# A change to a kernel

A Trainium2 kernel in raw Bass. Each change is traced through the code before it is run; then its result is given, and at the end why.

## The inputs

From the reference program:

~~~python
D_MODEL = 1024
BATCH = 1
SEQ = 512
DEPTH = 2
N_HEADS = 8
Q_LORA = 256
KV_LORA = 128
QK_NOPE = 64
QK_ROPE = 32
QK_DIM = QK_NOPE + QK_ROPE
V_DIM = 64
ATTN_WIDTH = N_HEADS * V_DIM
ROPE_THETA = 10000.0
Q_BLOCK = 128
D_SSM = 512
GROUP_CH = 16
N_GROUPS = D_SSM // GROUP_CH
STATE = 64
DT_MIN = 0.001
DT_MAX = 0.1
D_FF = ((8 * D_MODEL + 3 * 256 - 1) // (3 * 256)) * 256
IN_COLS = Q_LORA + KV_LORA + QK_ROPE + D_SSM + 2 * D_MODEL
EPS = 1e-6
kernel_name = "mla_s5_gated_hybrid_encoder"
_drawn_inputs = setup_inputs
def setup_inputs(seed: int = 0) -> dict:
    key = jax.random.key(seed)
    ks = jax.random.split(key, 32)
    def nrm(k, shape, fan_in):
        return jax.random.normal(k, shape, jnp.float32) * (fan_in ** -0.5)
    def gain(k, shape):
        return 1.0 + 0.02 * jax.random.normal(k, shape, jnp.float32)
    L = DEPTH
    n_idx = jnp.arange(STATE, dtype=jnp.float32)
    lam_re = -0.5 + 0.01 * jax.random.normal(ks[15], (L, 2, N_GROUPS, STATE), jnp.float32)
    lam_im = math.pi * n_idx + 0.01 * jax.random.normal(ks[16], (L, 2, N_GROUPS, STATE), jnp.float32)
    log_dt = jax.random.uniform(ks[17], (L, 2, N_GROUPS), jnp.float32,
                                minval=math.log(DT_MIN), maxval=math.log(DT_MAX))
    return {
        "x": jax.random.normal(ks[0], (BATCH, SEQ, D_MODEL), jnp.float32),
        "norm1_g": gain(ks[1], (L, D_MODEL)),
        "w_in": nrm(ks[2], (L, D_MODEL, IN_COLS), D_MODEL),
        "q_lat_g": gain(ks[3], (L, Q_LORA)),
        "w_uq": nrm(ks[4], (L, Q_LORA, N_HEADS * QK_DIM), Q_LORA),
        "kv_lat_g": gain(ks[5], (L, KV_LORA)),
        "w_uk": nrm(ks[6], (L, KV_LORA, N_HEADS * QK_NOPE), KV_LORA),
        "w_uv": nrm(ks[7], (L, KV_LORA, N_HEADS * V_DIM), KV_LORA),
        "q_norm_g": gain(ks[8], (L, QK_DIM)),
        "k_norm_g": gain(ks[9], (L, QK_DIM)),
        "w_attn_up": nrm(ks[10], (L, ATTN_WIDTH, D_MODEL), ATTN_WIDTH),
        "ssm_lam_re": lam_re,
        "ssm_lam_im": lam_im,
        "ssm_log_dt": log_dt,
        "ssm_b_re": nrm(ks[11], (L, 2, N_GROUPS, STATE, GROUP_CH), 2 * GROUP_CH),
        "ssm_b_im": nrm(ks[12], (L, 2, N_GROUPS, STATE, GROUP_CH), 2 * GROUP_CH),
        "ssm_c_re": nrm(ks[13], (L, 2, N_GROUPS, GROUP_CH, STATE), 2 * STATE),
        "ssm_c_im": nrm(ks[14], (L, 2, N_GROUPS, GROUP_CH, STATE), 2 * STATE),
        "ssm_d": jax.random.normal(ks[18], (L, D_SSM), jnp.float32),
        "w_glu": nrm(ks[19], (L, D_SSM, 2 * D_MODEL), D_SSM),
        "w_o": nrm(ks[20], (L, D_MODEL, D_MODEL), D_MODEL),
        "norm2_g": gain(ks[21], (L, D_MODEL)),
        "w_ffn_gate": nrm(ks[22], (L, D_MODEL, D_FF), D_MODEL),
        "w_ffn_up": nrm(ks[23], (L, D_MODEL, D_FF), D_MODEL),
        "w_ffn_down": nrm(ks[24], (L, D_FF, D_MODEL), D_FF),
    }
def setup_inputs(seed=0):
    import zlib
    import numpy as np
    out = dict(_drawn_inputs(seed))
    spreads = {}
    factors = {'norm1_g': 7.756,
     'q_lat_g': 8.0,
     'kv_lat_g': 8.0,
     'q_norm_g': 8.0,
     'k_norm_g': 8.0,
     'ssm_lam_re': 8.0,
     'ssm_b_re': 3.269,
     'ssm_b_im': 3.287,
     'ssm_c_re': 3.261,
     'ssm_c_im': 3.247,
     'norm2_g': 2.679}
    for name, (base, spread) in spreads.items():
        noise = np.random.default_rng([zlib.crc32(name.encode()), seed]).standard_normal(out[name].shape)
        drawn = base * np.exp(spread * noise) if base else spread * noise
        out[name] = jnp.asarray(drawn.astype(out[name].dtype))
    for name, factor in factors.items():
        out[name] = (out[name] * factor).astype(out[name].dtype)
    return out
~~~

## The kernel

This version passes the check below. Parts that the changes do not touch are left out, as marked.

~~~python
from contextlib import ExitStack
import numpy as np
import concourse.bass as bass
from concourse import mybir
ALU = mybir.AluOpType
ACT = mybir.ActivationFunctionType
AX = mybir.AxisListType
F32 = mybir.dt.float32
F32R = mybir.dt.float32r
P = 128
D_MODEL, SEQ, DEPTH = 1024, 512, 2
HEADS, QK, NOPE, ROPE, VD = 8, 96, 64, 32, 64
# ... lines 13 to 17 left out
KT = D_MODEL // P
# ... lines 19 to 27 left out
BLOCKS = D_SSM // P
# ... lines 29 to 67 left out
def build(nc, xT, stream, gcols, gqk, grows, dskip, params, cmat, rope, ident_in, out):
    with ExitStack() as ctx:
# ... lines 70 to 155 left out
        S = r.take("S", [P, 2, C8, NCH])
# ... lines 157 to 203 left out
        of = RS
# ... lines 205 to 252 left out
        u_taken = sem("u_taken")
        u_sent = sem("u_sent")
        lat_copied = sem("lat_copied")
        lat_sq = sem("lat_sq")
        lat_rms = sem("lat_rms")
# ... lines 258 to 277 left out
        y_done = sem("y_done")
# ... lines 279 to 345 left out
        def _(sp):
# ... lines 347 to 377 left out
            def load_input(b):
                sp.wait_ge(in_stored[b], 16)
                sp.dma_start(InT[b][:].rearrange("p r c q -> p (r c q)"), in_scr[0, b]).then_inc(v_loaded[b], 16)
                sp.wait_ge(u_sent, 16 * (b + 1))
# ... lines 382 to 498 left out
        def _(act):
# ... lines 500 to 600 left out
            def load_u(l, b):
                act.wait_ge(u_sent, 64 * l + 16 * (b + 1))
                act.dma_start(U[b % 2][:].rearrange("p g k -> p (g k)"),
                              u_scr[b].rearrange("s (c g) k -> (s c) (g k)", g=BG)).then_inc(v_loaded[b % 2], 16)
            def load_block(l, b):
                load_maps(l, b)
                load_taps(l, b)
                load_u(l, b)
            def output_y(l, b):
                act.wait_ge(y_done, BLOCKS * l + b + 1)
                if BLOCKS * l + b:
                    act.wait_ge(y_sent, 16 * (BLOCKS * l + b))
                copy(Yt[:].rearrange("p (q g k) -> p g q k", g=2, k=NCH),
                     ps[:, 6:8, 0:PG * NCH].rearrange("p g (q k) -> p g q k", k=NCH)).then_inc(y_copied, 1)
                if b + 2 < BLOCKS:
                    load_u(l, b + 2)
                    load_maps(l, b + 2)
                    load_taps(l, b + 2)
                act.wait_ge(y_copied, BLOCKS * l + b + 1)
                act.dma_start(y_scr[b].rearrange("s (c g) k -> (s c) (g k)", g=BG), Yt[:]).then_inc(y_sent, 16)
            def turned_latents(l, c):
                act.wait_ge(latT_ps, LC * l + c + 1)
                at = GCOLS * l + 2 * KT + c
                copy(latTh[:, c, :], ps[:, LAT_BANK[l][c], :], scale=gcol[:, at:at + 1]).then_inc(latTh_ready, 1)
            def prepare(l, at):
                if at == 0:
                    load_gains(l)
                    load_params(l)
                if at == 1:
                    step_sizes(l)
                if at == 2:
                    trigs(l)
                    scaled_gain(l)
                if at == PREP_AT[0] - 1:
                    store_turns(l)
                for b, first in enumerate(PREP_AT):
                    if at == first + 3:
                        input_map(l, b, 0, 2)
                    if at == first + 4:
                        input_map(l, b, 1, 2)
                        store_input_map(l, b)
                        store_cp(l, b)
                    if at == first + 5:
                        taps(l, b)
                    if at == first + 7:
                        store_taps(l, b)
            for l in range(0, DEPTH):
                if l == 0:
                    act.wait_ge(col_loaded, 16)
                    for k in range(KT):
                        squared_x(l, k)
                        if k == 4:
                            step_sizes(0)
                        if k == 5:
                            gain_slab(1)
                    gain_slab(2)
                    trigs(0)
                    load_gains(0)
                    act.wait_ge(const_set, 1)
                    scaled_gain(0)
                else:
                    split(l, S_U + AHEAD)
                    split(l, S_LAT)
                act.wait_ge(stat_ready, 2 * l + 1)
                act.activation(RS[:], ps[:, 4, :], ACT.Sqrt, bias=eps[:], scale=1.0 / D_MODEL).then_inc(rms_ready, 1)
                if l:
                    act.wait_ge(slab_done, RING + SLABS * l)
                    act.wait_ge(xg_ready, KT * l + KT)
                    load_maps(l, 0)
                    load_taps(l, 0)
                    load_maps(l, 1)
                    load_taps(l, 1)
                for j in range(4):
                    if l == 0:
                        gain_slab(3 + j)
                    elif j < 3:
# ... lines 677 to 688 stand in the diff
                act.wait_ge(rcol_ready, l + 1)
                for t in range(TT):
                    copy(LZ[:, t, :], ps[:, 4 + t, 0:LAT], scale=rscol[:, t:t + 1]).then_inc(lat_copied, 1)
                if l:
                    split(l, S_LAT + AHEAD + 3)
                act.drain()
                for t in range(TT):
                    act.activation(ps[:, 4 + t, 0:Q_LORA], LZ[:, t, 0:Q_LORA], ACT.Square, accum_out=lst[:, 0, t:t + 1])
                    act.activation(ps[:, 4 + t, Q_LORA:LC * P], LZ[:, t, Q_LORA:LC * P], ACT.Square,
                                   accum_out=lst[:, 1, t:t + 1])
                    act.activation(ps[:, 4 + t, LC * P:LAT], LZ[:, t, LC * P:LAT], ACT.Square,
                                   accum_out=kss[:, t:t + 1])
# ... lines 701 to 708 stand in the diff
                if l == 0:
                    def turned_map(b):
                        input_map(0, b, 0, 4)
                        input_map(0, b, 1, 6)
                    gain_slab(10)
                    taps(0, 0)
                    gate_out(0)
                    turned_map(0)
                    gain_slab(11)
                    gate_out(1)
                    gain_slab(12)
                    turned_map(1)
                    gate_out(2)
                    gain_slab(13)
                    taps(0, 1)
                    gate_out(3)
                    for k in range(0, 4):
                        normed_x(0, k)
                    gain_slab(14)
                    turned_map(2)
                    gain_slab(15)
                    taps(0, 2)
                    gate_out(4)
                    gate_out(5)
                    gain_slab(16)
                    for k in range(4, KT):
                        normed_x(0, k)
                    turned_map(3)
                    split(0, S_GATE + 9)
                    gate_out(6)
                    split(0, S_GATE + 10)
                    taps(0, 3)
                    gate_out(7)
                    split(0, S_GATE + 11)
                    split(0, S_GATE + 12)
                    gate_out(8)
                    gate_out(9)
                    split(0, S_GATE + 13)
                    output_y(0, 0)
                    split(0, S_GATE + 14)
                    gate_out(10)
                    gate_out(11)
                    split(0, S_GATE + 15)
                    output_y(0, 1)
                    split(0, S_ATT)
                    gate_out(12)
                    split(0, S_ATT + 1)
                    gate_out(13)
                    split(0, S_ATT + 2)
                    output_y(0, 2)
                    turned_latents(0, 0)
                    turned_latents(0, 1)
                    gate_out(14)
                    turned_latents(0, 2)
                    gate_out(15)
                    output_y(0, 3)
# ... lines 765 to 778 stand in the diff
                    gate_out(2 * KT - 2)
                    gate_out(2 * KT - 1)
                split(l, S_ATT + AHEAD)
                def raw(i):
                    act.wait_ge(qkv_ps, PAIRS * TT * l + i + 1)
                    copy(qkv[i // TT][:, i % TT, :], ps[:, qkv_bank(i), 0:QKV]).then_inc(qkv_copied, 1)
                def root(first, last):
                    act.wait_ge(qk_ss, PAIRS * l + last)
                    act.activation(ast[:, first:last], ast[:, first:last], ACT.Sqrt, bias=eps[:], scale=1.0 / QK).then_inc(qk_rms, 1)
                def v_high(hp):
                    if hp >= 2:
                        act.wait_ge(pv_done, 4 * (PAIRS * l + hp - 1))
                    elif hp:
                        act.wait_ge(k_normed, PAIRS * l + 1)
                        act.wait_ge(q_ready, PAIRS * l + 1)
                        act.wait_ge(v_ready, PAIRS * l + 1)
                    copy(vh[hp % 2][:], qkv[hp][:, :, QKC:QKV]).then_inc(vh_ready, 1)
                def turned(hp, i):
                    n = PAIRS * l + hp
                    c, bank = (TURN if hp else TURN_FIRST)[i]
                    act.wait_ge(qkT_ps, 4 * n + i + 1)
                    copy(qkTh[hp % 2][:, c, :], ps[0:QK, bank, :], scale=gcol2[:, c // 2:c // 2 + 1]).then_inc(qkTh_ready, 1)
                def scales(hp):
                    n = PAIRS * l + hp
                    act.wait_ge(r_ps, n + 1)
                    if hp:
                        act.wait_ge(o_scaled, 2 * n)
                    else:
                        act.wait_ge(q_ready, n + 1)
                        act.wait_ge(v_ready, n + 1)
                    copy(Rn[:], ps[:, 6, :]).then_inc(r_copied, 1)
                def output(hp):
                    n = PAIRS * l + hp
                    act.wait_ge(o_scaled, 2 * n + 2)
                    copy(oTh[:, hp, :], of[:]).then_inc(oh_ready, 1)
                def squared(i):
                    hp, t = i // TT, i % TT
                    if hp == 3:
                        act.wait_ge(qk_ss, PAIRS * l + 2)
                    act.activation(qks[1][:, t, :], ps[:, qkv_bank(i), 0:QKC], ACT.Square).then_inc(qk_sqa, 1)
                for i in range(PAIRS * TT):
                    raw(i)
                    if i // TT % 2:
                        squared(i)
                    if i == 8:
                        root(0, 2)
                        v_high(0)
                for i in range(4):
                    turned(0, i)
                for a in range(STEPS + 2):
                    hp, u = a // UNITS, a % UNITS
                    at = STEPS * l + a
                    if 2 <= a < STEPS + 2:
                        v = a - 2
                        act.wait_ge(pT_ps, at - 1)
                        if v >= 4 and v % 2 == 0:
                            act.wait_ge(pv_done, 4 * PAIRS * l + v // 2 - 1)
                        copy(pTh[:, v // 2 % 2, :, v % 2 * P:(v % 2 + 1) * P],
                             ps[:, 2 + v % 2, :].rearrange("p (t q) -> p t q", q=P)).then_inc(pTh_ready, 1)
                    if a < STEPS:
                        e = a % DEEP
                        act.wait_ge(max_ready, at + 1)
                        if a >= DEEP:
                            act.wait_ge(pT_ps, at - 2)
                        if hp >= 2 and u == 0:
                            act.wait_ge(prc_ready, PAIRS * l + hp - 1)
                        act.activation(prob[e][:], ps[:, a % 2, :], ACT.Exp, bias=nmx[:, e:e + 1],
                                       accum_out=psm[:, hp % 2, u:u + 1]).then_inc(exp_ready, 1)
                    if a == 4:
                        root(2, PAIRS)
                    if a < STEPS and hp + 1 < PAIRS:
                        if u in (4, 6):
                            turned(hp + 1, u - 4)
                            turned(hp + 1, u - 3)
                        if u == 7:
                            v_high(hp + 1)
# ... lines 855 to 920 left out
        def _(dve):
# ... lines 922 to 1120 left out
            for l in range(0, DEPTH):
# ... lines 1122 to 1130 left out
                            last.then_inc(first_ready, 1)
                    last.then_inc(raw_ready, 1)
                    for k in range(KT):
                        summed_x(l, k)
                    angles(0)
                    scales(0)
                dve.wait_ge(rms_ready, 2 * l + 1)
                dve.reciprocal(RS[:], RS[:]).then_inc(rs_ready, 1)
                dve.drain()
                for j in range(4):
                    dve.wait_ge(slab_done, RING + SLABS * l + S_U + j + 1)
                    if j:
                        dve.wait_ge(u_sent, 64 * l + 16 * j)
                    tt(uT[:].rearrange("p s k -> p k s"), ps[:, j, :].rearrange("p (k s) -> p k s", s=CHUNK),
                       RS[:].rearrange("p (k s) -> p k s", s=CHUNK), MUL).then_inc(u_taken, 1)
                    if j == 2:
                        dve.wait_ge(rcol_ps, l + 1)
                        cp(rscol[:], ps[:, 0, 0::P]).then_inc(rcol_ready, 1)
                    if l == 0:
                        if j == 0:
                            powers(0)
                        if j == 1:
                            input_matrix(0)
                        if j == 2:
                            ordered_powers(0)
                            input_powers(0, 0, 0)
                def gate(g):
                    dve.wait_ge(slab_done, RING + SLABS * l + S_GATE + g + 1)
                    tt(gates[:, g, :], ps[:, g % 2, :], RS[:], MUL).then_inc(gate_free, 1)
                def latents():
                    dve.wait_ge(lat_rms, l + 1)
                    dve.reciprocal(lst[:], lst[:])
                    kr = LZ[:, :, LC * P:LAT]
                    tt(kr, kr, grow[:, 1:2, :].broadcast_to([P, TT, ROPE]), MUL)
                    dve.drain()
                    for t in range(TT):
                        ts(LZ[:, t, 0:Q_LORA], LZ[:, t, 0:Q_LORA], lst[:, 0, t:t + 1], None, MUL)
                        ts(LZ[:, t, Q_LORA:LC * P], LZ[:, t, Q_LORA:LC * P], lst[:, 1, t:t + 1], None, MUL)
                    k1_, k2_ = LZ[:, :, LC * P:LC * P + HALF], LZ[:, :, LC * P + HALF:LAT]
                    cos, sin = csb[:, 0, :, :], csb[:, 1, :, :]
                    for o, a, b in ((0, k1_, cos), (1, k2_, sin), (2, k2_, cos), (3, k1_, sin)):
                        tt(krt[:, o, :, :], a, b, MUL)
                    dve.drain()
                    tt(KR[:, :, 0:HALF], krt[:, 0, :, :], krt[:, 1, :, :], SUB)
                    tt(KR[:, :, HALF:ROPE], krt[:, 2, :, :], krt[:, 3, :, :], ADD)
                    for o, trig, g in ((0, cos, 0), (1, sin, 1), (2, cos, 1), (3, sin, 0)):
                        tt(ctab[:, o, :, :], trig, grow[:, 0:1, g * HALF:(g + 1) * HALF].broadcast_to([P, TT, HALF]), MUL)
                    dve.drain().then_inc(latn_ready, 1)
                def states(b):
                    i = b % 2
                    TR = turns_of(CPTR[i])
                    done = BLOCKS * l + b
                    cp(dec[:], rdec[:, l, C8 * b:C8 * b + C8][:, :, None].broadcast_to([P, C8, NCH]))
                    dve.drain()
                    dve.memset(dec[:, :, 0], 0.0)
                    dve.wait_ge(ctd_loaded[i], 16 * (2 * l + b // 2 + 1))
                    dve.wait_ge(v_ps, done + 1)
                    T0, T1 = (TR[:, r].rearrange("p c k -> p (c k)") for r in range(2))
                    tt(RV[:, 0, :], ps[:, V_BANK[l], :], T0, MUL)
                    tt(RV[:, 1, :], ps[:, V_BANK[l] + 1, :], T0, MUL)
                    tt(RT[:, 0, :], ps[:, V_BANK[l] + 1, :], T1, MUL)
                    tt(RT[:, 1, :], ps[:, V_BANK[l], :], T1, MUL).then_inc(v_taken, 1)
                    dve.drain()
                    tt(RV[:, 0, :], RV[:, 0, :], RT[:, 0, :], ADD)
                    tt(RV[:, 1, :], RV[:, 1, :], RT[:, 1, :], SUB)
                    dve.drain()
                    for r in range(2):
                        dve.tensor_tensor_scan(RT[:, r, :], dec[:].rearrange("p c k -> p (c k)"), RV[:, r, :], 0.0, MUL, ADD)
                    dve.drain()
                    tt(RV[:, 0, :], RT[:, 0, :], T0, MUL)
                    tt(RV[:, 1, :], RT[:, 1, :], T0, MUL)
                    dve.drain()
                    tt(RT[:, 0, :], RT[:, 0, :], T1, MUL)
                    tt(RT[:, 1, :], RT[:, 1, :], T1, MUL)
                    dve.drain()
# ... lines 1206 to 1211 stand in the diff
                        a, b_ = (w.rearrange("p (c k) -> p c k", k=NCH) for w in (RV[:, r, :], RT[:, 1 - r, :]))
                        tt(S[:, r, 0::2, 1:NCH], a[:, 0::2, 0:NCH - 1], b_[:, 0::2, 0:NCH - 1], op)
                        last = tt(S[:, r, 1::2, 0:NCH - 1], a[:, 1::2, NCH - 2::-1], b_[:, 1::2, NCH - 2::-1], op)
                    last.then_inc(s_ready, 1)
                    dve.drain()
                def turned_latents(c):
                    dve.wait_ge(latTh_ready, LC * l + c + 1)
                    at = GCOLS * l + 2 * KT + c
                    stt(latTl[:, c, :], ps[:, LAT_BANK[l][c], :], gcol[:, at:at + 1], latTh[:, c, :].bitcast(F32), MUL, SUB)\
                        .then_inc(latT_ready, 1)
                def remainder(n):
                    s = n % RING
                    dve.wait_ge(wh_ready, n + 1 - RAW)
                    dve.wait_ge(slab_done, n + 1)
                    tt(wl[:, s, :], stage[:, (n - RAW) % STAGES, :], wh[:, s, :].bitcast(F32), SUB).then_inc(wl_ready, 1)
                if l == 0:
                    input_powers(0, 0, 1)
                    output_powers(0, 0, 0)
                    output_powers(0, 0, 1)
                    turns(0, (1, 2, 4, 8))
                    input_powers(0, 1, 0)
                    gate(0)
                    input_powers(0, 1, 1)
                    output_powers(0, 1, 0)
                    latents()
                    gate(1)
                    direct_taps(0, 0)
                    output_powers(0, 1, 1)
                    gate(2)
                    input_powers(0, 2, 0)
                    input_powers(0, 2, 1)
                    gate(3)
                    turns(0, (16,))
                    output_powers(0, 2, 0)
                    direct_taps(0, 1)
                    output_powers(0, 2, 1)
                    gate(4)
                    input_powers(0, 3, 0)
                    gate(5)
                    input_powers(0, 3, 1)
                    turns(0, (32,))
                    gate(6)
                    output_powers(0, 3, 0)
                    direct_taps(0, 2)
                    output_powers(0, 3, 1)
                    gate(7)
                    remainder(S_GATE + 9)
                    remainder(S_GATE + 10)
                    for k in range(KT):
# ... lines 1261 to 1267 stand in the diff
                    remainder(S_GATE + 11)
                    remainder(S_GATE + 12)
                    states(1)
                    gate(10)
                    remainder(S_GATE + 13)
                    gate(11)
                    remainder(S_GATE + 14)
                    remainder(S_GATE + 15)
                    dve.wait_ge(in_stored[1], 32)
                    gate(12)
                    states(2)
                    gate(13)
                    states(3)
                    gate(14)
                    for c in range(LC):
                        turned_latents(c)
                    gate(15)
                else:
                    states(0)
                    gate(0)
                    latents()
                    gate(1)
                    states(1)
# ... lines 1291 to 1299 stand in the diff
                    turned_latents(2)
                    for g in range(9, 2 * KT):
                        gate(g)
                def squares(hp):
                    for t in range(TT):
                        i = hp * TT + t
                        o = ps[:, qkv_bank(i), 0:QKC]
                        dve.wait_ge(qkv_copied, PAIRS * TT * l + i + 1)
                        tt(qks[0][:, t, :], o, qkv[hp][:, t, 0:QKC], MUL).then_inc(qk_sq, 1)
                    dve.drain()
                def sums(hp):
                    q = qks[hp % 2]
                    if hp % 2:
                        dve.wait_ge(qk_sqa, 8 * l + 4 * (hp // 2 + 1))
                    dve.tensor_reduce(ast[:, hp, 0, :], q[:, :, 0:2 * QK].rearrange("p t (h q) -> p t h q", h=2),
                                      AX.X, ADD)
                    dve.tensor_reduce(ast[:, hp, 1, :], q[:, :, 2 * QK:QKC].rearrange("p t (h q) -> p t h q", h=2),
                                      AX.X, ADD)
                    dve.drain()
                    k2 = ast[:, hp, 1, :].rearrange("p (t h) -> p t h", h=2)
                    tt(k2, k2, kss[:, :, None].broadcast_to([P, TT, 2]), ADD).then_inc(qk_ss, 1)
                def inverse(first, last):
                    dve.wait_ge(qk_rms, 2 * l + (2 if first else 1))
                    dve.reciprocal(ast[:, first:last], ast[:, first:last]).then_inc(qk_inv, 1)
                    dve.drain()
                def normed_keys(hp):
                    inv = ast[:, hp, 1, :].rearrange("p (t h) -> p t h", h=2)
                    if hp:
                        dve.wait_ge(qkT_ps, 4 * (PAIRS * l + hp))
                    tt(KW_[:, :, :, 0:NOPE], qkv[hp][:, :, 2 * QK:QKC].rearrange("p t (h q) -> p t h q", h=2),
                       inv[:, :, :, None].broadcast_to([P, TT, 2, NOPE]), MUL)
                    tt(KW_[:, :, :, NOPE:QK], KR[:, :, None, :].broadcast_to([P, TT, 2, ROPE]),
                       inv[:, :, :, None].broadcast_to([P, TT, 2, ROPE]), MUL).then_inc(k_normed, 1)
                def turned(hp, i):
                    n = PAIRS * l + hp
                    c, bank = (TURN if hp else TURN_FIRST)[i]
                    dve.wait_ge(qkTh_ready, 4 * n + (i + 1))
                    stt(qkTl[hp % 2][:, c, :], ps[0:QK, bank, :], gcol2[:, c // 2:c // 2 + 1],
                        qkTh[hp % 2][:, c, :].bitcast(F32), MUL, SUB).then_inc(qkT_ready, 1)
                def scaled(hp):
                    n = PAIRS * l + hp
                    dve.wait_ge(r_copied, n + 1)
                    if hp:
                        dve.wait_ge(oh_ready, n)
                    for h in range(2):
                        half = slice(h * VD, (h + 1) * VD)
                        dve.wait_ge(pv_done, 4 * n + 2 * h + 2)
                        tt(of[half, :], ps[half, 4 + h, :], Rn[half, :], MUL).then_inc(o_scaled, 1)
                    dve.drain()
                def output(hp):
                    dve.wait_ge(oh_ready, PAIRS * l + hp + 1)
                    tt(oTl[:, hp, :], of[:], oTh[:, hp, :].bitcast(F32), SUB).then_inc(o_ready, 1)
                squares(0)
                sums(0)
                sums(1)
                inverse(0, 2)
                normed_keys(0)
                squares(2)
                for i in range(4):
                    turned(0, i)
                for a in range(STEPS + 2):
                    hp, u = a // UNITS, a % UNITS
                    at = STEPS * l + a
                    if a < STEPS:
                        e = a % DEEP
                        dve.wait_ge(score_ps, at + 1)
                        dve.reduce_max(nmx[:, e:e + 1], ps[:, a % 2, :], AX.X, negate=True).then_inc(max_ready, 1)
                    if a in (1, 2):
                        sums(a + 1)
                    if a == 5:
                        inverse(2, PAIRS)
                    if a and u == 0:
                        dve.wait_ge(exp_ready, at)
                        dve.reciprocal(prc[:, (hp - 1) % 2, :], psm[:, (hp - 1) % 2, :]).then_inc(prc_ready, 1)
                    if 2 <= a < STEPS + 2:
                        v = a - 2
# ... lines 1376 to 1464 left out
        def _(pe):
# ... lines 1466 to 1507 left out
            for l in range(0, DEPTH):
# ... lines 1509 to 1559 left out
                def gate(g):
                    ready(S_GATE + g)
                    pe.wait_ge(gate_free, 2 * KT * l + g + 1)
                    for k in range(KT):
                        last = projected(ps[:, g % 2, :], S_GATE + g, k, k == 0, k == KT - 1)
                    last.then_inc(slab_done, 1)
                def inputs(b):
                    i = b % 2
                    pe.wait_ge(v_loaded[i], 32 * (2 * l + b // 2 + 1))
                    if b:
                        pe.wait_ge(v_taken, BLOCKS * l + b)
                    for q in range(PG):
                        for d in range(2):
                            c = 2 * q + d
                            for r in range(2):
                                for gi in range(2):
                                    rhs = U[i][:, 2 * q + gi, ::-1] if d else U[i][:, 2 * q + gi, :]
                                    last = pe.matmul(ps[gi * STATE:(gi + 1) * STATE, V_BANK[l] + r, c * NCH:(c + 1) * NCH],
                                                     InT[i][:, r, c, gi * STATE:(gi + 1) * STATE], rhs,
                                                     start=True, stop=True)
                    last.then_inc(v_ps, 1)
                def outputs(b):
                    i = b % 2
                    CP = maps_of(CPTR[i])
                    pe.wait_ge(toep_loaded[i], 16 * (2 * l + b // 2 + 1))
                    pe.wait_ge(ctd_loaded[i], 16 * (2 * l + b // 2 + 1))
                    if b:
                        pe.wait_ge(y_copied, BLOCKS * l + b)
                    for gi in range(2):
                        for q in range(PG):
                            pe.matmul(ps[:, 6 + gi, q * NCH:(q + 1) * NCH], Toep[i][:, 2 * q + gi, :], U[i][:, 2 * q + gi, :],
                                      start=(q == 0), stop=False, skip_group_check=True)
                    pe.wait_ge(s_ready, BLOCKS * l + b + 1)
                    for q in range(PG):
                        for d in range(2):
                            at = (1 - d) * GCH
                            for r in range(2):
                                for gi in range(2):
                                    h = slice(gi * STATE, (gi + 1) * STATE)
                                    last = pe.matmul(ps[:, 6 + gi, q * NCH:(q + 1) * NCH], CP[h, r, 2 * q + d, at:at + P],
                                                     S[h, r, 2 * q + d, :], start=False, stop=(d == 1 and r == 1),
                                                     skip_group_check=True)
                    last.then_inc(y_done, 1)
                def turned_latents(c):
                    if c == 0:
                        pe.wait_ge(latn_ready, l + 1)
                    if c == 2:
                        pe.wait_ge(latT_ready, LC * l + 1)
                    for t in range(TT):
                        last = pe.transpose(ps[:, LAT_BANK[l][c], t * P:(t + 1) * P], LZ[:, t, c * P:(c + 1) * P], ident)
                    last.then_inc(latT_ps, 1)
                if l == 0:
                    def turned_map(b):
                        input_map(0, b, 0, 4)
                        input_map(0, b, 1, 6)
                    gate(0)
                    taps(0, 0)
                    gate(1)
                    pe.wait_ge(lat_rms, 1)
                    turned_map(0)
                    gate(2)
                    turned_map(1)
                    gate(3)
                    taps(0, 1)
                    gate(4)
                    turned_map(2)
                    gate(5)
                    taps(0, 2)
                    gate(6)
                    turned_map(3)
                    gate(7)
                    gate(8)
                    taps(0, 3)
                    pe.wait_ge(inT_ready, 2 * BLOCKS)
                    inputs(0)
                    for k in range(KT):
                        pe.wait_ge(xl_ready, k + 1)
                    gate(9)
                    inputs(1)
                    gate(10)
                    outputs(0)
                    gate(11)
                    outputs(1)
                    gate(12)
                    inputs(2)
                    gate(13)
                    inputs(3)
                    gate(14)
                    outputs(2)
                    pe.wait_ge(k_ready, BLOCKS)
                    turned_latents(0)
                    turned_latents(1)
                    gate(15)
                    turned_latents(2)
                    outputs(3)
# ... lines 1655 to 1677 stand in the diff
                pe.wait_ge(latT_ready, LC * l + LC)
                def qkv_tile(hp, t):
                    i = hp * TT + t
                    if t == 0:
                        pe.wait_ge(wl_ready, SLABS * l + S_ATT + hp + 1 - RAW)
                    if hp == 2:
                        pe.wait_ge(qk_sq, 8 * l + t + 1)
                    if hp == 3:
                        pe.wait_ge(qk_sqa, 8 * l + t + 1)
                    if i >= 4 and t == 3:
                        pe.wait_ge(qkv_copied, PAIRS * TT * l + i - 3)
                        pe.sem_inc(slab_done, 1)
                    wp = [w[:, (SLABS * l + S_ATT + hp) % RING, :] for w in (wh, wl)]
                    tok = slice(t * P, (t + 1) * P)
                    o = ps[:, qkv_bank(i), :]
                    for c in range(QC):
                        products(o[:, 0:2 * QK], (latTh[:, c, tok], latTl[:, c, tok]),
                                 [w[:, c * 2 * QK:(c + 1) * 2 * QK] for w in wp], c == 0, c == QC - 1)
                    last = products(o[:, 2 * QK:QKV], (latTh[:, QC, tok], latTl[:, QC, tok]),
                                    [w[:, 4 * QK:4 * QK + 2 * P] for w in wp], True, True)
                    last.then_inc(qkv_ps, 1)
                def turn(hp, half):
                    n = PAIRS * l + hp
                    if half == 0:
                        pe.wait_ge(q_ready, n + 1)
                        pe.wait_ge(k_normed, n + 1)
                    for i in (2 * half, 2 * half + 1):
                        c, bank = (TURN if hp else TURN_FIRST)[i]
                        if half and hp:
                            pe.wait_ge(qkT_ready, 4 * n + i - 1)
                        for t in range(TT):
                            last = pe.transpose(ps[0:QK, bank, t * P:(t + 1) * P], (QW, KW_)[c // 2][:, t, c % 2, :],
                                                ident)
                        last.then_inc(qkT_ps, 1)
                for hp in range(PAIRS):
                    for t in range(TT):
                        qkv_tile(hp, t)
                pe.wait_ge(qkv_copied, PAIRS * TT * (l + 1))
                pe.sem_inc(slab_done, 1)
                pe.wait_ge(qk_sq, 8 * (l + 1))
                turn(0, 0)
                turn(0, 1)
                pe.wait_ge(qk_sqa, 8 * (l + 1))
                for a in range(STEPS + 3):
                    hp, u = a // UNITS, a % UNITS
                    n = PAIRS * l + hp
                    at = STEPS * l + a
                    if a < STEPS:
                        h, tok = u // TT, slice((u % TT) * P, (u % TT + 1) * P)
                        if u % TT == 0:
                            pe.wait_ge(qkT_ready, 4 * n + 2 * (h + 1))
                        if a >= 2:
                            pe.wait_ge(exp_ready, at - 1)
                        qh, ql = qkTh[hp % 2], qkTl[hp % 2]
                        products(ps[:, a % 2, :], (qh[:, h, tok], ql[:, h, tok]),
                                 (qh[:, 2 + h, :], ql[:, 2 + h, :]), True, True).then_inc(score_ps, 1)
                        if hp + 1 < PAIRS and u in (4, 6):
                            if u == 4 and hp:
                                pe.wait_ge(r_copied, n)
                            turn(hp + 1, (u - 4) // 2)
                    if 2 <= a < STEPS + 2:
                        v = a - 2
                        pe.wait_ge(exp_ready, at - 1)
                        if v >= 2:
                            pe.wait_ge(pT_ready, at - 3)
                        for t in range(TT):
                            last = pe.transpose(ps[:, 2 + v % 2, t * P:(t + 1) * P],
                                                prob[v % DEEP][:, t * P:(t + 1) * P], ident)
                        last.then_inc(pT_ps, 1)
                    if a > UNITS and u == 1:
                        pe.wait_ge(prc_ready, n)
                        pe.wait_ge(qkT_ready, 4 * n)
                        for h in range(2):
                            for t in range(TT):
                                c = h * TT + t
# ... lines 1753 to 1899 left out
def kernel(**inputs):
    import concourse.bacc as bacc
    from concourse.bass_utils import run_bass_kernel_spmd
    data = lay_out(**{k: np.asarray(v) for k, v in inputs.items()})
# ... lines 1904 to 1913 left out
~~~

## The check

Each version is built for the chip and then run in the instruction-level simulator with its race detector on. The run must end, and the outputs must be finite and agree with the reference within bounds. A version can fail by a data race, a semaphore race, a deadlock, NaN or inf, wrong values, a read of memory that it has not written, or a refusal by the build. The simulator fills memory that was never written with NaN and refuses most reads of bytes that still belong to an earlier tile. The race detector takes semaphore waits and drains, with what follows from them, as order. Queue order serves between TensorE's matmuls and transposes, except in the row-tile case below; on another engine it does not order a compute instruction's write after an earlier compute instruction's read, whatever the distance. It also counts as data races, when nothing orders them, two engines on one PSUM bank and 32-partition quadrant, reads included; two matmuls from different row tiles of one tiling mode into one bank and quadrant; and two Pool instructions in which different Q7 cores both read or both write the same 16 partitions, the cores being counted from each operand's start partition. A wait on an engine's compute instruction covers its earlier compute instructions. Most reads of SBUF or PSUM bytes last written under another tensor's name are refused, padding included.

## Change 1, to the kernel above

~~~diff
--- before.py
+++ after.py
@@ -677,12 +677,13 @@
                         split(l, S_LAT + 1 + j)
                     act.wait_ge(u_taken, 4 * l + j + 1)
                     act.dma_start(u_scr[j].rearrange("s p k -> p s k"), uT[:]).then_inc(u_sent, 16)
+                    if l and j >= 2:
+                        load_u(l, j - 2)
                 if l == 0:
                     gain_slab(7)
                     gain_slab(8)
                     gain_slab(9)
                 if l:
-                    load_u(l, 0)
                     split(l, S_LAT + AHEAD + 1)
                     split(l, S_LAT + AHEAD + 2)
                 act.wait_ge(slab_done, RING + SLABS * l + S_LAT + 4)
@@ -701,8 +702,6 @@
                 act.drain()
                 act.activation(lst[:, 0, :], lst[:, 0, :], ACT.Sqrt, bias=eps[:], scale=1.0 / Q_LORA)
                 act.activation(lst[:, 1, :], lst[:, 1, :], ACT.Sqrt, bias=eps[:], scale=1.0 / KV_LORA).then_inc(lat_rms, 1)
-                if l:
-                    load_u(l, 1)
                 def gate_out(g):
                     act.wait_ge(gate_free, 2 * KT * l + g + 3)
                     act.activation(gates[:, g, :], gates[:, g, :], ACT.Sigmoid).then_inc(gate_done, 1)
@@ -765,14 +764,13 @@
                 else:
                     for g in range(2 * KT):
                         split(l, S_GATE + AHEAD + g)
-                        if g in (2, 5, 8):
-                            output_y(l, g // 3)
-                        if g == 8:
+                        if g in (2, 3, 6):
+                            output_y(l, (2, 3, 6).index(g))
+                        if g == 7:
                             turned_latents(l, 0)
                             turned_latents(l, 1)
-                        if g == 9:
+                        if g == 8:
                             turned_latents(l, 2)
-                        if g == 11:
                             output_y(l, 3)
                         if g >= 2:
                             gate_out(g - 2)
@@ -1206,6 +1204,7 @@
                     if done:
                         dve.wait_ge(y_done, done)
                     if b == 0:
+                        dve.wait_ge(u_sent, 64 * l + 64)
                         dve.memset(S[:, :, 0::2, 0], 0.0)
                         dve.memset(S[:, :, 1::2, NCH - 1], 0.0)
                     for r, op in ((0, SUB), (1, ADD)):
@@ -1261,7 +1260,6 @@
                         normed_x(0, k)
                     direct_taps(0, 3)
                     dve.wait_ge(in_stored[0], 32)
-                    dve.wait_ge(u_sent, 16 * BLOCKS)
                     gate(8)
                     states(0)
                     gate(9)
@@ -1291,9 +1289,10 @@
                     for g in (2, 3, 4):
                         gate(g)
                     states(2)
-                    for g in (5, 6, 7):
-                        gate(g)
+                    gate(5)
+                    gate(6)
                     states(3)
+                    gate(7)
                     turned_latents(0)
                     turned_latents(1)
                     gate(8)
@@ -1655,23 +1654,26 @@
                 else:
                     inputs(0)
                     gate(0)
+                    inputs(1)
                     gate(1)
-                    for b in range(BLOCKS - 1):
-                        inputs(b + 1)
-                        if b == 0:
-                            pe.wait_ge(lat_rms, l + 1)
-                        outputs(b)
-                        if b + 2 < BLOCKS:
-                            for g in range(3 * b + 2, 3 * b + 5):
-                                gate(g)
+                    gate(2)
+                    pe.wait_ge(lat_rms, l + 1)
+                    outputs(0)
+                    gate(3)
+                    outputs(1)
+                    gate(4)
+                    inputs(2)
+                    gate(5)
+                    inputs(3)
+                    gate(6)
+                    outputs(2)
+                    gate(7)
                     turned_latents(0)
                     turned_latents(1)
                     gate(8)
                     turned_latents(2)
-                    gate(9)
-                    gate(10)
                     outputs(3)
-                    for g in range(11, 2 * KT):
+                    for g in range(9, 2 * KT):
                         gate(g)
                 pe.wait_ge(gate_free, 2 * KT * l + 2 * KT + 2)
                 pe.wait_ge(y_copied, BLOCKS * l + BLOCKS)
~~~

### Trace

1. The hunks in order.
 - ACT layer 1: `load_u(l, j - 2)` runs inside the four-trip u loop. The later `load_u(l, 0)` and `load_u(l, 1)` go (U, `v_loaded`, `u_sent`).
 - ACT gate loop: `output_y` 0, 1, 2 run at g = 2, 3, 6, latents 0 and 1 at 7, latents 2 and `output_y(3)` at 8.
 - DVE `states(0)` of each layer: new wait `u_sent >= 64l+64` before the S memsets. The layer-0 wait of 64 before `gate(8)` goes.
 - DVE layer 1: `gate(7)` moves behind `states(3)`.
 - PE layer 1: new interleaving of inputs, outputs and gates (V banks, banks 0, 1, 6, 7).

2. Can the early loads block ACT? At j=2 ACT has waited `u_taken >= 7`. DVE's third take itself waited `u_sent >= 96`, so `load_u(1,0)`, which needs 80, passes. At j=3, `u_taken >= 8` implies 112, above the 96 that `load_u(1,1)` needs. `u_scr[0]` and `u_scr[1]` are complete before they are read.

3. Is U free that early? ACT executed `output_y(0,3)` after `y_done >= 4`, so every layer-0 matmul reading U[0] and U[1] is complete. Against uT: the old `load_u(1,1)` needed only `u_sent >= 96` while store 3 could be in flight, so likely `U[1]` and `uT` are apart. Other overlays of U lie in unprinted allocation lines.

4. `v_loaded` counts: `inputs(0)` waits 96 in layer 1. That is 64 from layer 0 plus two increments of 16 (map and u). `load_u(1,2)` and `load_maps(1,2)` follow `y_done >= 5`, hence follow `inputs(0)`, so no later increment can fill the 96. The same holds for slot 1.

5. Which orders went with the moved load? Formerly its completion implied `u_taken >= 8` and stood behind store 3 on the ACT queue. Now it implies only 7 and stands in front of store 3. The S memset could therefore meet store 3 reading uT. The new `dve.wait_ge(u_sent, 64 * l + 64)` gives 64 in layer 0 and 128 in layer 1, the full totals. The Trainium skill (DMA: Bandwidth & Descriptors) says that the full completion increment means the data has landed, so S is protected. dec, RV and RT are written before that wait; whether any shares uT bytes is in unprinted allocations.

6. The same weaker implication touches PSUM. `inputs(0)` writes V_BANK[1] and the next bank. It precedes `lat_rms`, and ACT's squares occupy banks 4 to 7, while gates own 0 and 1, so the V banks are apparently 2 and 3. DVE reads bank 3 at j=3 and bank 0 for rscol after j=2. Is PE behind those reads? In layer 0, `gate(0)` writes bank 0 with no `inputs(0)` in front, under `gate_free >= 1`; a guard for the bank must stand in lines 1509 to 1559. Those deciding lines are left out. The printed lines neither close bank 3 nor show it unguarded.

7. Gate handshake: `gate_out(g)` waits 16l+g+3 and PE `gate(g)` waits 16l+g+1, so PE `gate(g)` needs DVE `gate(g-2)`. The split sequence gives AHEAD = 3: S_LAT through S_LAT+6 come before S_GATE+3. Taking the tightest ring, ACT trip g needs PE `gate(g)` done, and PE `gate(g)` needs ACT trip g-3.

8. First trips in layer 1. PE `inputs(0)` and `gate(0)` run. `inputs(1)` needs `v_taken >= 5`, from DVE `states(0)`. `gate(1)` passes; `gate(2)` needs DVE `gate(0)`, next after `states(0)`. The `lat_rms` wait is met because ACT produces it before its gate loop. `outputs(0)` needs `s_ready >= 5`. ACT g=2 then copies y0 and loads block 2. `gate(3)` needs DVE `gate(1)`, which is behind latents only. `outputs(1)` needs `y_copied >= 5` (ACT g=2) and `s_ready >= 6`; `states(1)` needs `v_ps >= 6` and `y_done >= 5`, both earlier on PE. ACT g=3 gets `y_done >= 6`.

9. Middle trips. `gate(4)` needs DVE `gate(2)`. `inputs(2)` needs `v_loaded[0] >= 128`, loads issued at ACT g=2, and `v_taken >= 6`. `gate(5)` uses the split from g=2 and DVE `gate(3)`. `inputs(3)` needs `states(2)`, which follows DVE `gate(4)`; its V data and `y_done >= 6` precede. `gate(6)` uses split g=3. `outputs(2)` needs `y_copied >= 6` and `s_ready >= 7`. ACT g=6 gets `y_done >= 7`.

10. Last trips. DVE `gate(5)`, `gate(6)` and `states(3)` have `v_ps >= 8` and `y_done >= 7`. PE `gate(7)` needs only DVE `gate(5)`. Latents 0 and 1 go to ACT g=7, and DVE takes them after `gate(7)`. PE `gate(8)` needs DVE `gate(6)`. Latents 2 waits `latT_ready >= LC+1`, from DVE after `states(3)`. `outputs(3)` needs `s_ready >= 8` and `y_copied >= 7`; ACT g=8 gets `y_done >= 8`. `gate(9)` needs DVE `gate(7)` and split g=6. No cycle appears.

11. PSUM reuse: does a latent bank meet bank 6 or 7? In the old order latents 0 ran straight behind `outputs(2)`, unordered with ACT's y copy, and DVE's latents 2 read was unordered with `outputs(3)`; all latent banks therefore avoid 6 and 7. Latents 0 and 1 also ran unordered with the `states(3)` V reads, so they avoid the V banks. Latents 2 remains behind `states(3)` by `latT_ready`.

12. S, U and map reuse: `states(b)` waits `y_done` of the previous outputs before writing S. `output_y(0)` reloads U[0], the maps and the taps only after `outputs(0)`, and its TR reads precede `s_ready`. Moving `gate(7)` does not bring it before its PE `slab_done`.

13. Weighing: counts and deadlock close on the printed lines. The riskiest new access is `inputs(0)` on bank 3, since its load is issued after `u_taken` 7 instead of 8; layer 0's need for a guard before `gate(0)` points to one, though it is unprinted. The S/uT reuse closes on the new `u_sent` wait. A pass is forecast, with a data race as the leading alternative.

Verdict before the run: it passes the check (chance of passing: 69 in 100).

### Result

The version passed the check. It also gave the right result on a Trainium2 chip.

## Why change 1 passed

A near version failed with a data race:

~~~text
RaceCondition: Single-core race (core 0)
WRITE(S_70) without proper synchronization with prior op READ(uT_73) that updates u_sent to 128, but this WRITE only waited on u_sent >= 112. The prior op is SDMA packets on HWDGE queue of Activation (qActDynamicHW) engines 0,1,2,3,4,5,6,7,8,9,10,11,12,13,14,15 (#79 on engine 0).
Prior Instruction I-2672 : ACT DMACopy wait:S[u_taken]>=8 out=[dt.float32@u_scr_set+196608:[[64, 128], [8192, 8], [1, 64]]] in=[dt.float32@uT_73_set:[[512, 128], [64, 8], [1, 64]]] queue=qActDynamicHW mode=Copy oob_is_err=True cce_op=AluOpType.bypass single_packet=False ant_dge_precooked=True  update:S[u_sent]+=16
[cut]
~~~

From that version to this one:

~~~diff
--- before.py
+++ after.py
@@ -1205,4 +1205,5 @@
                         dve.wait_ge(y_done, done)
                     if b == 0:
+                        dve.wait_ge(u_sent, 64 * l + 64)
                         dve.memset(S[:, :, 0::2, 0], 0.0)
                         dve.memset(S[:, :, 1::2, NCH - 1], 0.0)
@@ -1260,5 +1261,4 @@
                     direct_taps(0, 3)
                     dve.wait_ge(in_stored[0], 32)
-                    dve.wait_ge(u_sent, 16 * BLOCKS)
                     gate(8)
                     states(0)
~~~

The place most easily broken is the reuse of the `uT` bytes by `S` in layer 1. `load_u(1, 0)` now issues at j = 2, ahead of the fourth `u` store, so the chain `v_loaded`, `v_ps`, `states(0)` no longer says anything about that store. The strongest `u_sent` wait DVE had passed was the one at j = 3, 64 + 48 = 112.

The near version's message names exactly this: a write of `S_70` against I-2672's read of `uT_73`, which raises `u_sent` to 128, with only `u_sent >= 112` waited. That version kept `dve.wait_ge(u_sent, 16 * BLOCKS)`, a wait for 64 in layer 0 alone. This one has `dve.wait_ge(u_sent, 64 * l + 64)` ahead of both memsets: 64 in layer 0, 128 in layer 1.

The deciding rule is the checker's: a DVE write needs semaphore order after an earlier read of the same bytes by a DMA on ACT's queue. The DMA page of the Trainium skill adds that the full increment means the data has landed.

In the first kernel `load_u(l, 0)` stood behind all four stores on ACT's queue. Likely that protected it: the same page says a later descriptor's completion implies that earlier ones in that queue of that engine have finished reading.

The trace in hindsight. Step 5 decided it: it found the load moved ahead of store 3 and closed the `S` write with the wait for 128. The handshake numbers recount correctly, among them 96 and 128 for `v_loaded[0]` and 5 to 7 for `y_done`. Step 6 rested on left-out lines and left bank 3 open; step 5 left open whether `dec`, `RV` or `RT` share bytes with `uT`. The pass settles both for the checker, not for the chip's timing. Step 3 inferred from the old order that `U[1]` and `uT` are apart, and step 7 inferred AHEAD = 3 from the split sequence and took its ring limit as an assumption.

To carry over. When a DMA load is moved ahead of a store on the same queue, check whether its completion was what showed the store had finished reading, and whether the next write to those bytes now waits for the store's full semaphore total in every layer.
